# MoE expert phases: the light experts' gated-hidden and w2 stages moved one block later, across the item list and the tensor, scalar and vector engines

A Trainium2 kernel in raw Bass, reviewed for correctness before it was run.

## The reference

~~~python
import jax, jax.numpy as jnp
from jax import lax
import numpy as np
D_MODEL = 1024
BATCH = 1
SEQ = 256
DEPTH = 2
N_MEM = 256
BRANCH_WIDTH = 512
N_BRANCH = 3
MLA_HEADS = 8
MLA_NOPE = 64
MLA_ROPE = 32
MLA_QK = MLA_NOPE + MLA_ROPE
MLA_V = BRANCH_WIDTH // MLA_HEADS
Q_RANK = 384
KV_RANK = 256
ROPE_THETA = 10000.0
Q_BLOCK = 128
SG_CHUNK = 128
SG_GROUPS = 4
SG_WIDTH = BRANCH_WIDTH
X_HEADS = 4
X_HEAD_DIM = BRANCH_WIDTH // X_HEADS
D_FF = 2688
N_EXPERTS = 8
TOP_K = 2
D_FF_EXPERT = 3584
N_DENSE = (DEPTH + 1) // 2
N_MOE = DEPTH // 2
EPS = 1e-6
P_DQ = Q_RANK
P_DKV = KV_RANK
P_KR = MLA_ROPE
P_SG = 2 * SG_WIDTH
P_XQ = X_HEADS * X_HEAD_DIM
P_GATE = N_BRANCH * D_MODEL
P_TOTAL = P_DQ + P_DKV + P_KR + P_SG + P_XQ + P_GATE
SPLITS = [P_DQ, P_DQ + P_DKV, P_DQ + P_DKV + P_KR, P_DQ + P_DKV + P_KR + P_SG,
          P_DQ + P_DKV + P_KR + P_SG + P_XQ]
kernel_name = 'hybrid_mla_sgmlp_mem_moe_encoder'
def rmsnorm(x, g):
    xf = x.astype(jnp.float32)
    y = xf * lax.rsqrt(jnp.mean(xf * xf, axis=-1, keepdims=True) + EPS)
    return (y * g.astype(jnp.float32)).astype(x.dtype)
def rope(t, positions):
    r = t.shape[-1]
    inv_freq = 1.0 / (ROPE_THETA ** (jnp.arange(0, r, 2, dtype=jnp.float32) / r))
    ang = positions.astype(jnp.float32)[..., None] * inv_freq
    cos = jnp.cos(ang)[:, :, None, :]
    sin = jnp.sin(ang)[:, :, None, :]
    tf = t.astype(jnp.float32)
    t1, t2 = tf[..., : r // 2], tf[..., r // 2:]
    out = jnp.concatenate([t1 * cos - t2 * sin, t1 * sin + t2 * cos], axis=-1)
    return out.astype(t.dtype)
def mla_branch(c_q_raw, c_kv_raw, k_r_raw, positions, g_q, g_kv, w_uq, w_uk, w_uv):
    b, s, _ = c_q_raw.shape
    c_q = rmsnorm(c_q_raw, g_q)
    q = (c_q @ w_uq).reshape(b, s, MLA_HEADS, MLA_QK)
    q = jnp.concatenate([q[..., :MLA_NOPE], rope(q[..., MLA_NOPE:], positions)], axis=-1)
    q = q * (MLA_QK ** -0.5)
    c_kv = rmsnorm(c_kv_raw, g_kv)
    k_nope = (c_kv @ w_uk).reshape(b, s, MLA_HEADS, MLA_NOPE)
    v = (c_kv @ w_uv).reshape(b, s, MLA_HEADS, MLA_V)
    k_rope = rope(k_r_raw[:, :, None, :], positions)
    k = jnp.concatenate([k_nope, jnp.broadcast_to(k_rope, (b, s, MLA_HEADS, MLA_ROPE))], axis=-1)
    qb = q.reshape(b, s // Q_BLOCK, Q_BLOCK, MLA_HEADS, MLA_QK).transpose(1, 0, 2, 3, 4)
    def attend(q_blk):
        sc = jnp.einsum('bqhd,bkhd->bhqk', q_blk, k).astype(jnp.float32)
        pr = jax.nn.softmax(sc, axis=-1).astype(v.dtype)
        return jnp.einsum('bhqk,bkhd->bqhd', pr, v)
    o = lax.map(attend, qb)
    return o.transpose(1, 0, 2, 3, 4).reshape(b, s, MLA_HEADS * MLA_V)
def spatial_gating_branch(z, g_v, w_s, b_s):
    b, s, _ = z.shape
    z = jax.nn.gelu(z)
    u, v = z[..., :SG_WIDTH], z[..., SG_WIDTH:]
    v = rmsnorm(v, g_v)
    vc = v.reshape(b, s // SG_CHUNK, SG_CHUNK, SG_GROUPS, SG_WIDTH // SG_GROUPS)
    sg = jnp.einsum('gij,bnjgc->bnigc', w_s, vc) + b_s.T[None, None, :, :, None]
    return u * sg.reshape(b, s, SG_WIDTH)
def memory_branch(q_raw, mem_n, w_mkv):
    b, s, _ = q_raw.shape
    q = q_raw.reshape(b, s, X_HEADS, X_HEAD_DIM) * (X_HEAD_DIM ** -0.5)
    kv = mem_n @ w_mkv
    m = kv.shape[1]
    k = kv[..., :BRANCH_WIDTH].reshape(b, m, X_HEADS, X_HEAD_DIM)
    v = kv[..., BRANCH_WIDTH:].reshape(b, m, X_HEADS, X_HEAD_DIM)
    sc = jnp.einsum('bshd,bmhd->bhsm', q, k).astype(jnp.float32)
    pr = jax.nn.softmax(sc, axis=-1).astype(v.dtype)
    return jnp.einsum('bhsm,bmhd->bshd', pr, v).reshape(b, s, BRANCH_WIDTH)
def swiglu(h, w1, w3, w2):
    return (jax.nn.silu(h @ w1) * (h @ w3)) @ w2
def moe_swiglu(h, w_router, w1, w3, w2):
    logits = (h @ w_router).astype(jnp.float32)
    top_v, top_i = lax.top_k(logits, TOP_K)
    wts = jax.nn.softmax(top_v, axis=-1)
    combine = jnp.sum(jax.nn.one_hot(top_i, N_EXPERTS, dtype=jnp.float32) * wts[..., None], axis=-2)
    combine = combine.astype(h.dtype)
    out = jnp.zeros_like(h)
    for e in range(N_EXPERTS):
        out = out + combine[..., e:e + 1] * swiglu(h, w1[e], w3[e], w2[e])
    return out
def setup_inputs(seed: int = 0) -> dict:
    key = jax.random.key(seed)
    ks = iter(jax.random.split(key, 40))
    f32 = jnp.float32
    def nrm(shape, fan_in):
        return jax.random.normal(next(ks), shape, f32) * (fan_in ** -0.5)
    def gain(shape):
        return 1.0 + 0.02 * jax.random.normal(next(ks), shape, f32)
    x = jax.random.normal(next(ks), (BATCH, SEQ, D_MODEL), f32)
    mem = jax.random.normal(next(ks), (BATCH, N_MEM, D_MODEL), f32)
    positions = jnp.broadcast_to(jnp.arange(SEQ, dtype=jnp.int32), (BATCH, SEQ))
    return {
        'x': x,
        'mem': mem,
        'positions': positions,
        'g_mix': gain((DEPTH, D_MODEL)),
        'w_in': nrm((DEPTH, D_MODEL, P_TOTAL), D_MODEL),
        'g_q': gain((DEPTH, Q_RANK)),
        'g_kv': gain((DEPTH, KV_RANK)),
        'w_uq': nrm((DEPTH, Q_RANK, MLA_HEADS * MLA_QK), Q_RANK),
        'w_uk': nrm((DEPTH, KV_RANK, MLA_HEADS * MLA_NOPE), KV_RANK),
        'w_uv': nrm((DEPTH, KV_RANK, MLA_HEADS * MLA_V), KV_RANK),
        'g_sg': gain((DEPTH, SG_WIDTH)),
        'w_s': nrm((DEPTH, SG_GROUPS, SG_CHUNK, SG_CHUNK), SG_CHUNK),
        'b_s': gain((DEPTH, SG_GROUPS, SG_CHUNK)),
        'g_mem': gain((D_MODEL,)),
        'w_mkv': nrm((DEPTH, D_MODEL, 2 * BRANCH_WIDTH), D_MODEL),
        'w_br': nrm((DEPTH, N_BRANCH, BRANCH_WIDTH, D_MODEL), BRANCH_WIDTH),
        'b_gate': 0.02 * jax.random.normal(next(ks), (DEPTH, N_BRANCH, D_MODEL), f32),
        'w_out': nrm((DEPTH, D_MODEL, D_MODEL), D_MODEL),
        'g_ffn': gain((DEPTH, D_MODEL)),
        'dense_w1': nrm((N_DENSE, D_MODEL, D_FF), D_MODEL),
        'dense_w3': nrm((N_DENSE, D_MODEL, D_FF), D_MODEL),
        'dense_w2': nrm((N_DENSE, D_FF, D_MODEL), D_FF),
        'w_router': nrm((N_MOE, D_MODEL, N_EXPERTS), D_MODEL),
        'moe_w1': nrm((N_MOE, N_EXPERTS, D_MODEL, D_FF_EXPERT), D_MODEL),
        'moe_w3': nrm((N_MOE, N_EXPERTS, D_MODEL, D_FF_EXPERT), D_MODEL),
        'moe_w2': nrm((N_MOE, N_EXPERTS, D_FF_EXPERT, D_MODEL), D_FF_EXPERT),
        'g_final': gain((D_MODEL,)),
    }
def reference(x, mem, positions, g_mix, w_in, g_q, g_kv, w_uq, w_uk, w_uv, g_sg, w_s, b_s,
              g_mem, w_mkv, w_br, b_gate, w_out, g_ffn, dense_w1, dense_w3, dense_w2,
              w_router, moe_w1, moe_w3, moe_w2, g_final):
    b, s, d = x.shape
    mem_n = rmsnorm(mem, g_mem)
    for l in range(DEPTH):
        h = rmsnorm(x, g_mix[l])
        p = h @ w_in[l]
        c_q, c_kv, k_r, z_sg, q_x, gate_logits = jnp.split(p, SPLITS, axis=-1)
        y_a = mla_branch(c_q, c_kv, k_r, positions, g_q[l], g_kv[l], w_uq[l], w_uk[l], w_uv[l])
        y_b = spatial_gating_branch(z_sg, g_sg[l], w_s[l], b_s[l])
        y_c = memory_branch(q_x, mem_n, w_mkv[l])
        ys = jnp.stack([y_a, y_b, y_c], axis=2)
        yd = jnp.einsum('bsnw,nwd->bsnd', ys, w_br[l])
        gates = jax.nn.sigmoid(gate_logits.reshape(b, s, N_BRANCH, d) + b_gate[l])
        x = x + jnp.sum(gates * yd, axis=2) @ w_out[l]
        h = rmsnorm(x, g_ffn[l])
        if l % 2 == 0:
            j = l // 2
            x = x + swiglu(h, dense_w1[j], dense_w3[j], dense_w2[j])
        else:
            j = l // 2
            x = x + moe_swiglu(h, w_router[j], moe_w1[j], moe_w3[j], moe_w2[j])
    return rmsnorm(x, g_final)
_drawn_inputs = setup_inputs
def setup_inputs(seed=0):
    import zlib
    import numpy as np
    out = dict(_drawn_inputs(seed))
    spreads = {}
    factors = {'g_q': 6.596,
     'g_kv': 5.954,
     'g_sg': 9.946,
     'g_mem': 8.0,
     'b_gate': 4.501,
     'g_final': 7.881,
     'b_s': 7.286,
     'g_ffn': 3.768}
    for name, (base, spread) in spreads.items():
        noise = np.random.default_rng([zlib.crc32(name.encode()), seed]).standard_normal(out[name].shape)
        drawn = base * np.exp(spread * noise) if base else spread * noise
        out[name] = __import__('jax').numpy.asarray(drawn.astype(out[name].dtype))
    for name, factor in factors.items():
        out[name] = (out[name] * factor).astype(out[name].dtype)
    return out
~~~

## The kernel before

This version passed the check below.

Parts that the change does not touch are left out, as marked.

~~~python
import itertools
from contextlib import ExitStack
import numpy as np
import concourse.bass as bass
from concourse import mybir
F32 = mybir.dt.float32
F32R = mybir.dt.float32r
I32 = mybir.dt.int32
U32 = mybir.dt.uint32
ALU = mybir.AluOpType
ACT = mybir.ActivationFunctionType
AX_X = mybir.AxisListType.X
P = 128
CAP = 128
LIGHT = 64
ROLES = "HLHLHLHH"
RAW = 7
MIX_RAW = 3
SPLIT = 3
EARLY = 4
SLOT = 2048
HALF = 512
EPS = 1e-6
TWO_PI = 6.283185307179586
# ... lines 25 to 165 left out
PER_FILL = 18
# ... lines 167 to 194 left out
def build(nc, x, mem, positions, g_mix, w_in, g_q, g_kv, w_uq, w_uk, w_uv, g_sg, w_s, b_s, g_mem,
          w_mkv, w_br, b_gate, w_out, g_ffn, dense_w1, dense_w3, dense_w2, w_router, moe_w1, moe_w3,
          moe_w2, g_final, out):
    DEPTH, D, PT = w_in.shape
    SEQ = x.shape[1]
    QR, KVR = g_q.shape[1], g_kv.shape[1]
    SG = g_sg.shape[1]
    G = w_s.shape[1]
    NBR, BW = w_br.shape[1], w_br.shape[2]
    NOPE, ROPE, H, XH = 64, 32, 8, 4
    QK = NOPE + ROPE
    FD, FE, NE = dense_w1.shape[2], moe_w2.shape[2], moe_w2.shape[1]
    T, KD = SEQ // P, D // P
    KB = BW // P
    FCD, FCM = FD // P, FE // P
    BD, BM = 2, 4
    ND, NM = -(-FCD // BD), FCM // BM
    W = SLOT // KD
    assert T == 2 and KD == 8 and W == 256 and NM * BM == FCM and NM % 2 == 1
    C_KV, C_SG = QR, QR + KVR + ROPE
    C_XQ = C_SG + 2 * SG
    C_GATE = C_XQ + BW
    LAST = NE - 1
    light = [r == "L" for r in ROLES]
    HEAVY = NE - sum(light)
    assert len(ROLES) == NE and SEQ <= LIGHT + 2 * CAP and not light[0] and not light[LAST]
    OVER = 2 * NE
    JOBS = NE + OVER
    QS, XS = QK ** -0.5, (BW // XH) ** -0.5
    steps = mixer_steps(H, XH)
    groups = plan_psum(DEPTH, H, XH, FCD, NM, OVER)
    with ExitStack() as ctx:
        def sb(name, shape, dt=F32):
            return ctx.enter_context(nc.sbuf_tensor(name, shape, dt))
        def sem(name):
            return ctx.enter_context(nc.semaphore(name))
        banks = [ctx.enter_context(nc.psum_tensor(f"bank{i}", [P, HALF], F32)) for i in range(8)]
# ... lines 232 to 333 left out
        rows_by_slot = nc.dram_tensor("rows_by_slot", [JOBS, CAP, D], F32, kind="Internal").ap()
        y_by_slot = nc.dram_tensor("y_by_slot", [NE, CAP, D], F32, kind="Internal").ap()
# ... lines 336 to 341 left out
        pick_f = cT[:, 4, 8 * NE:8 * NE + 2 * T].rearrange("p (n t) -> p n t", n=2)
        def by_slot(rows):
            return rows.rearrange("p (c s) -> p c s", c=BM)
        routed = hn[:, :, :].rearrange("p t c -> p (t c)").rearrange("p (k s) -> p k s", k=KD)
# ... lines 346 to 431 left out
        for l in range(DEPTH):
# ... lines 433 to 461 left out
            if l % 2 == 0:
# ... lines 463 to 466 left out
                for b in range(ND + 1):
                    if b < ND:
                        z = min((b + 1) * BD * P, FD)
                        for name, w in (("w1", dense_w1), ("w3", dense_w3)):
                            piece((name, l, b), RAW, rows(w[j], b * BD * P, z))
                    if b:
                        piece(("w2", l, b - 1), RAW,
                              rows(dense_w2[j], 0, D, (b - 1) * BD * P, min(b * BD * P, FD)))
        E0 = sum(1 for p in pieces if p[3] is not None)
        def e_source(kind, b, half, e):
            if kind == "w2":
                r0 = (b * BM + half * BM // 2) * P
                src = moe_w2[0, :, :, :][e, r0:r0 + BM // 2 * P, :]
                return src.rearrange("(k p) c -> p k c", p=P)
            w = moe_w1 if kind == "w1" else moe_w3
            return w[0, :, b, half, :, :, :][e, :, :, :].rearrange("k p c -> p k c")
        def halves(p, *blocks):
            return [(p, kind, b, half) for kind, b in blocks for half in range(2)]
        def head_items(p):
            return halves(p, ("w1", 0), ("w3", 0))
        def mid_items(p):
            return [i for b in range(1, NM) for i in halves(p, ("w1", b), ("w3", b), ("w2", b - 1))]
        e_items = head_items(0)
        for p in range(NE):
            e_items += mid_items(p) + (head_items(p + 1) if p < LAST else []) + halves(p, ("w2", NM - 1))
        N_E = len(e_items)
        PER_E = N_E // NE
        HEAD = len(head_items(0))
        e_items += head_items("over") + mid_items("over") + halves("over", ("w2", NM - 1))
        nth_item = {key: n for n, key in enumerate(e_items)}
        assert PER_E % RAW == 0 and PER_E % SPLIT == 0 and len(e_items) == N_E + PER_E
        for n in range(HEAD + EARLY):
            piece(("e", DEPTH - 1, n), RAW, e_source(*e_items[n][1:], 0))
        e_base = [16 * sum(len(p[2]) for p in pieces if p[1] == s and p[0][0] != "e") for s in range(RAW)]
        def raw_wait(eng, n):
            s = pieces[n][1]
            eng.wait_ge(raw_in[s], 16 * sum(len(p[2]) for p in pieces[:n + 1] if p[1] == s))
# ... lines 504 to 512 left out
        def reached(eng, name, j=0):
            count, per = marks[name]
            eng.wait_ge(products, count + per * j)
        def full(eng, name, j=0):
            reached(eng, name, j)
# ... lines 518 to 550 left out
        def room(name, after=0):
# ... lines 552 to 564 left out
            return len(split_order)
        def e_room(phase, kind, n):
            limit = marks[phase, kind, n][0]
            start, end = (N_E, N_E + PER_E) if phase == "over" else (0, N_E)
# ... lines 569 to 571 left out
            return i
        def light_block(p, b):
            return sum(light[:p]) * NM + b + 1
        FINAL = ((1, 0, HALF), (1, HALF, D))
        N_ZEROED = JOBS
        block = ctx.enter_context(nc.Block())
        N_CONST = 4
        @block.tensor
        def _(pe):
# ... lines 581 to 658 left out
            for l in range(DEPTH):
# ... lines 660 to 911 left out
                if l % 2 == 0:
                    def up(b_):
                        w1 = weight(("w1", l, b_), KD)
                        last = min(BD, FCD - b_ * BD) - 1
                        for cc in range(last + 1):
# ... lines 917 to 925 left out
                            mark(ins, name, *([("piece", "w3", l, b_)] if cc == last else []))
                    def down(b_):
                        m = min(BD, FCD - b_ * BD)
                        w2 = weight(("w2", l, b_), m)
# ... lines 930 to 942 left out
                    for b_ in range(ND + 1):
                        if b_ < ND:
                            up(b_)
                        if b_:
                            down(b_ - 1)
            l = DEPTH - 1
            pe.wait_ge(router_in, 16)
# ... lines 950 to 984 left out
                mark(ins, ("rows0", l, n))
            keep_clock(("rows0", l, 0), 2)
            pe.wait_ge(sel_ready, 1)
            for n in range(2):
                gather(n)
            def e_mark(ins, phase, n, *names):
                extra = [("piece", "e", DEPTH - 1, n)] if n < HEAD + EARLY else []
                mark(ins, ("item", n), *extra, *[(phase,) + i for i in names])
            def e_part(tile, ready, n, j):
                pe.wait_ge(ready, E0 + n + 1 + PER_E * j)
                k = 2 if e_items[n][1] == "w2" else 4
                return tile[:, (E0 + n) % SPLIT, :].rearrange("p (k c) -> p k c", k=k)
            def is_light(phase):
                return phase != "over" and light[phase]
            def up(phase, kind, b_, j=0, rows=None):
                name = {"w1": "e1", "w3": "e3"}[kind]
                b = claim((phase, name, b_), j)
                for half in range(2):
                    n = nth_item[phase, kind, b_, half]
                    w = e_part(whi, hi_ready, n, j)
                    if is_light(phase):
                        order = [(k, 0) for k in range(4)]
                    elif phase == 0 and b_ == 0:
                        order = [(k, a) for a in range(2) for k in range(4)]
                    else:
                        order = [(k, a) for k in range(4) for a in range(2)]
                    if rows is not None and phase != 0:
                        rows(half)
                    for k, a in order:
                        if rows is not None and phase == 0 and k == 0:
                            rows(half) if a else pe.wait_ge(rows_hi, half + 1)
                        nc.tensor.matmul(b[:, :], hselT[a][:, half, tok(k)], w[:, k, :],
# ... lines 1017 to 1022 left out
            def hidden_T(phase, b_, j=0):
                read(pe, (phase, "e3", b_), j)
                if is_light(phase):
                    read(pe, (phase, "e1", b_))
                    pe.wait_ge(fold_ready, 1)
                b = claim((phase, "eT", b_), j)
                if is_light(phase):
                    for i, src in enumerate((silu_m, g32_m)):
                        for c in range(BM):
                            a = (i * BM + c) * LIGHT
                            ins = nc.tensor.matmul(b[:, a:a + LIGHT], src[:, tok(c)], fold[:, 0:LIGHT],
                                                   start=True, stop=True)
                else:
                    for c in range(BM):
                        ins = nc.tensor.transpose(b[:, tok(c)], g32_m[:, tok(c)], ident[:, :])
                mark(ins, (phase, "eT", b_))
            def down(phase, b_, j=0, halves=(0, 1)):
                if 0 in halves:
                    if is_light(phase):
                        pe.wait_ge(g_lo, light_block(phase, b_))
                    else:
                        read(pe, (phase, "eT", b_), j)
                for half in halves:
                    i = nth_item[phase, "w2", b_, half]
                    last = b_ == NM - 1 and half == 1
                    w = (e_part(whi, hi_ready, i, j), e_part(wlo, lo_ready, i, j))
                    terms = ((0, 0), (0, 1)) if is_light(phase) else ((0, 0), (1, 0), (0, 1))
                    for n in range(2):
                        if b_ == 0 and half == 0:
                            claim((phase, "ey", n), j)
                        for c in range(2):
                            for a, p in terms:
                                ins = nc.tensor.matmul(banks[4 + n][:, :], gated_m[a][:, b_ % 2, tok(2 * half + c)],
                                                       w[p][:, c, n * HALF:(n + 1) * HALF],
                                                       start=(b_ + half + c + a + p == 0), stop=(last and c == 1 and p == 1))
# ... lines 1058 to 1072 left out
            def blocks(phase, j=0):
                for b_ in range(1, NM):
                    up(phase, "w1", b_, j)
                    if b_ == 1 and phase != "over" and phase and light[phase - 1]:
                        fold_result(phase - 1)
                    hidden_T(phase, b_ - 1, j)
                    if phase != "over" and phase < LAST and b_ == NM - 1:
                        pe.wait_ge(slots_moved, 32 * phase + 16)
                        rows_T(phase + 1)
                    up(phase, "w3", b_, j)
                    if phase == LAST and b_ == NM - 1:
                        down(phase, b_ - 1, j, (0,))
                        hidden_T(phase, b_, j)
                        down(phase, b_ - 1, j, (1,))
                    else:
                        down(phase, b_ - 1, j)
                    if phase == LAST and b_ == 2:
                        select_T(phase, j)
            def select_T(phase, j=0):
                pe.wait_ge(sel_ready, (3 if phase == "over" else 2) + j)
                b = claim((phase, "selT", 0), j)
                for t in range(T):
                    ins = nc.tensor.transpose(b[:, tok(t)], sel[:, t, :].bitcast(F32), ident[:, :])
                mark(ins, (phase, "selT", 0))
            def combine(phase, j=0):
                if phase == "over":
                    hidden_T(phase, NM - 1, j)
                    select_T(phase, j)
                down(phase, NM - 1, j)
                read(pe, (phase, "selT", 0), j)
                for n in range(2):
                    read(pe, (phase, "ey", n), j)
                    for t in range(T):
                        b = claim((phase, "scatter", 2 * n + t), j)
                        for a in range(2):
                            ins = nc.tensor.matmul(b[:, :], selT[:, t, :], y_part[a][:, n * HALF:(n + 1) * HALF],
                                                   start=(a == 0), stop=(a == 1))
                        mark(ins, (phase, "scatter", 2 * n + t))
            up(0, "w1", 0, 0, lambda half: read(pe, ("rows0", l, half)))
            up(0, "w3", 0)
            for p in range(NE):
                blocks(p)
                if p < LAST:
                    up(p + 1, "w1", 0, 0, lambda half: read(pe, (p + 1, "rows", half)))
                    hidden_T(p, NM - 1)
                    up(p + 1, "w3", 0)
                    down(p, NM - 1)
            combine(LAST)
            marks["over"] = [count, 0]
            pe.wait_ge(flag_ready, 1)
            overflow = pe.value_load(more[0:1, 0:1], min_val=0, max_val=1)
            with pe.If(overflow > 0):
                before, names = count, set(marks)
                with pe.Fori(0, OVER) as j:
                    pe.wait_ge(slots_moved, 16 * j + 16 * (2 * NE - 1))
                    rows_T("over", j)
                    up("over", "w1", 0, j, lambda half: read(pe, ("over", "rows", half), j))
                    up("over", "w3", 0, j)
                    blocks("over", j)
                    combine("over", j)
                for name in set(marks) - names:
                    marks[name][1] = count - before
                marks["over"][1] = count - before
        @block.sync
        def _(sp):
            last_in = {}
            empties = [rows_by_slot[i] for i in range(1, JOBS)] + [y_by_slot[LAST]]
            assert len(empties) == N_ZEROED
            to_zero = {}
            for i, empty in enumerate(empties):
                to_zero.setdefault((("w1", "w3")[i % 2], 0, 2 + i // 2 % (ND - 2)), []).append(empty)
            def wait_slot(slot, scratch):
                if slot in last_in:
# ... lines 1146 to 1148 left out
                    else:
                        sp.wait_ge(lo_ready, old[3] + 1)
                if scratch is not None:
                    read(sp, ("o", scratch, T - 1))
            for t in range(T):
                sp.dma_start(hn[:, t, :], mem[0, t * P:(t + 1) * P, :]).then_inc(mem_in[t], 16)
            for n, (key, slot, parts, n_split) in enumerate(pieces):
                if key == ("mv", 0, 1):
                    sp.dma_start(x_sb[:, :, :], x[0].rearrange("(t p) c -> p t c", p=P)).then_inc(x_in, 16)
                if key == ("out", DEPTH - 1, 0, 0):
                    reached(sp, ("ms", DEPTH - 1, XH - 1))
                    sp.dma_start(gain_row, g_ffn[DEPTH - 1].partition_broadcast(P)).then_inc(gain_row_in, 16)
                wait_slot(slot, stage(key) if slot >= MIX_RAW and n_split is not None else None)
                offset = 0
                for src in parts:
# ... lines 1164 to 1271 left out
        def _(act):
# ... lines 1273 to 1486 left out
                ins.then_inc(rows_hi, 1)
            n_done = HEAD + EARLY
            def e_hi(end, j=0):
                nonlocal n_done
                for n in range(n_done, end):
                    act.wait_ge(raw_in[n % RAW], e_base[n % RAW] + 16 * (n // RAW + 1) + 16 * (PER_E // RAW) * j)
                    if N_E <= n < N_E + SPLIT:
                        reached(act, "over", j)
                    else:
                        reached(act, ("item", n - SPLIT), j)
                    nc.scalar.activation(whi[:, (E0 + n) % SPLIT, :], raw[:, n % RAW, :], ACT.Copy).then_inc(hi_ready, 1)
                n_done = max(n_done, end)
            def is_light(phase):
                return phase != "over" and light[phase]
            def e_silu(phase, b_, j=0):
                b = full(act, (phase, "e1", b_), j)
                g = groups[phase, "e3", b_]
                act.wait_ge(bank_free[g.bank], g.use - 1 + g.per * j)
                free(nc.scalar.activation(silu_m, b[:, :], ACT.Copy if is_light(phase) else ACT.Silu), (phase, "e1", b_))
            def silu_folded(p, b_):
                b = full(act, (p, "eT", b_))
                nc.scalar.activation(silu_t, b[:, 0:BM * LIGHT], ACT.Silu).then_inc(silu_t_ready, 1)
            def hidden_hi(phase, b_, j=0):
                if is_light(phase):
                    read(act, (phase, "eT", b_))
                    nc.scalar.activation(by_slot(gated_m[0][:, b_ % 2, :])[:, :, 0:LIGHT],
                                         gated_t.rearrange("p (c s) -> p c s", c=BM), ACT.Copy).then_inc(g_hi, 1)
                    return
                b = full(act, (phase, "eT", b_), j)
                nc.scalar.activation(gated_m[0][:, b_ % 2, :], b[:, :], ACT.Copy).then_inc(g_hi, 1)
            def rows_hi_part(phase, j=0):
                for n in range(2):
                    b = full(act, (phase, "rows", n), j)
                    if is_light(phase):
                        ins = nc.scalar.activation(by_slot(hselT[0][:, n, :])[:, :, 0:LIGHT],
                                                   by_slot(b[:, :])[:, :, 0:LIGHT], ACT.Copy)
                    else:
                        ins = nc.scalar.activation(hselT[0][:, n, :], b[:, :], ACT.Copy)
                    ins.then_inc(rows_hi, 1)
            def store_result(p):
                if light[p]:
                    for n in range(2):
                        b = full(act, (p, "yf", n))
                        free(nc.scalar.activation(y_slot[:, n * HALF:(n + 1) * HALF], b[:, :], ACT.Copy), (p, "yf", n))
                    for n in range(2):
                        read(act, (p, "yf", n))
                else:
                    for n in range(2):
                        read(act, (p, "ey", n))
                act.dma_start(y_by_slot[p], y_slot).then_inc(slots_moved, 16)
            def blocks(phase, j=0):
                for b_ in range(1, NM):
                    e_hi(e_room(phase, "e1", b_), j)
                    if is_light(phase):
                        e_hi(e_room(phase, "eT", b_ - 1), j)
                        silu_folded(phase, b_ - 1)
                    e_silu(phase, b_, j)
                    if b_ == 1 and phase != "over" and phase and light[phase - 1]:
                        store_result(phase - 1)
                    if phase != "over" and phase < LAST and b_ == 4:
                        act.wait_ge(dispatched, 16 * 2 * T)
                        if phase:
                            reached(act, (phase, "rows", 1))
                        act.dma_start(row_in_slot, rows_by_slot[phase + 1]).then_inc(slots_moved, 16)
                    e_hi(e_room(phase, "eT", b_ - 1), j)
                    hidden_hi(phase, b_ - 1, j)
                    if phase == LAST and b_ == 3:
                        select_T(phase, j)
            def select_T(phase, j=0):
                b = full(act, (phase, "selT", 0), j)
                free(nc.scalar.activation(selT.rearrange("p t s -> p (t s)"), b[:, 0:T * P], ACT.Copy), (phase, "selT", 0))
            def combine(phase, j=0):
                end = N_E + PER_E if phase == "over" else N_E
                e_hi(min(e_room(phase, "eT", NM - 1), end - 1), j)
                hidden_hi(phase, NM - 1, j)
                if phase == "over":
                    select_T(phase, j)
                e_hi(end, j)
                for n in range(2):
                    b = full(act, (phase, "ey", n), j)
                    nc.scalar.activation(y_part[0][:, n * HALF:(n + 1) * HALF], b[:, :], ACT.Copy).then_inc(ey_hi, 1)
            hi_parts(room((0, "e1", 0)))
            e_silu(0, 0)
            hi_parts(len(split_order))
            for p in range(NE - 1):
                blocks(p)
                e_hi(e_room(p, "e3", NM - 1))
                reached(act, (p, "e3", NM - 1))
                rows_hi_part(p + 1)
                e_hi(e_room(p + 1, "e1", 0))
                if light[p]:
                    e_hi(e_room(p, "eT", NM - 1))
                    silu_folded(p, NM - 1)
                e_silu(p + 1, 0)
                e_hi(e_room(p, "eT", NM - 1))
                hidden_hi(p, NM - 1)
                e_hi(e_room(p, "ey", 0))
                act.wait_ge(slots_moved, 32 * p + 16)
                for n in range(2):
                    b = full(act, (p, "ey", n))
                    free(nc.scalar.activation(y_slot[:, n * HALF:(n + 1) * HALF], b[:, :], ACT.Copy), (p, "ey", n))
                if not light[p]:
                    store_result(p)
            act.wait_ge(flag_ready, 1)
            overflow = act.value_load(more[0:1, 0:1], min_val=0, max_val=1)
            blocks(LAST)
            combine(LAST)
            for n in range(4):
                read(act, (LAST, "scatter", n))
                half_square(n % 2, n // 2)
            with act.If(overflow > 0):
                with act.Fori(0, OVER) as j:
# ... lines 1599 to 1601 left out
                    n_done = N_E
                    e_hi(e_room("over", "e1", 0), j)
                    e_silu("over", 0, j)
                    blocks("over", j)
# ... lines 1606 to 1612 left out
        def _(dve):
# ... lines 1614 to 1619 left out
            V = nc.vector
# ... lines 1621 to 1629 left out
            def row_scales(i):
                dve.wait_ge(squares, N_SQ[i])
                halves = sumsq[:, 6:10].rearrange("p (t n) -> p t n", t=T)
                link(V.tensor_tensor(nr[:, 0, 6:8], halves[:, :, 0], halves[:, :, 1], ALU.add))
                means(6, 8, nr[:, 0, 6:8], D)
                inv_sqrt(6, 8)
            n_lo = 0
            def lo_parts(m_end):
                nonlocal n_lo
                for m in range(n_lo, m_end):
# ... lines 1640 to 1642 left out
                    V.tensor_tensor(wlo[:, m % SPLIT, 0:size], raw[:, pieces[n][1], 0:size],
                                    whi[:, m % SPLIT, 0:size].bitcast(F32), ALU.subtract).then_inc(lo_ready, 1)
                n_lo = max(n_lo, m_end)
            def normalise(i):
# ... lines 1647 to 1678 left out
            MAGIC = 12582912.0
# ... lines 1680 to 1696 left out
            for l in range(DEPTH):
# ... lines 1698 to 1792 left out
                link(V.tensor_copy(yT[0][:, 0, :, :], uT))
                V.tensor_tensor(yT[1][:, 0, :, :], uT, yT[0][:, 0, :, :].bitcast(F32), ALU.subtract).then_inc(yb_ready, 1)
                lo_parts(room(("q", l, 1, 1)))
                def rotate(t, dst, src, heads):
# ... lines 1797 to 1813 left out
                def gate_merge(n, half, t):
                    nonlocal gated
                    name = ("br", l, n, half, t)
                    gated += 1
                    dve.wait_ge(tanh_ready, gated)
                    b = full(dve, name)
                    total = hn[:, t, half * HALF:(half + 1) * HALF]
# ... lines 1821 to 2017 left out
            link(V.tensor_reduce(pos_e, pairs_e, AX_X, ALU.add))
            link(V.tensor_scalar(cap_e, order_e, float(HEAVY), float(LIGHT - CAP), ALU.is_ge, ALU.mult))
            link(V.tensor_scalar(cap_e, cap_e, float(CAP), None, ALU.add))
            link(V.tensor_tensor(hits_e, iota_e[:, :].unsqueeze(2).broadcast_to(square_e),
# ... lines 2022 to 2028 left out
            link(V.scalar_tensor_tensor(out=excess, in0=pos_e, scalar=-float(CAP), in1=cap_e, op0=ALU.mult,
                                        op1=ALU.subtract))
            link(V.scalar_tensor_tensor(out=excess, in0=iota_e[:, :], scalar=2.0 * CAP, in1=excess, op0=ALU.mult,
                                        op1=ALU.add))
# ... lines 2033 to 2039 left out
            link(V.tensor_reduce(slot_f[:, :, :], spot[:, :, :, :], AX_X, ALU.add))
            V.tensor_scalar(pick_f, slot_f[:, :, :], float(LAST * CAP), None, ALU.min)
            link(V.tensor_copy(slot_i[:, :, :], slot_f[:, :, :]))
            V.tensor_copy(pick_i[:, :, :], pick_f).then_inc(slots_known, 1)
            link(V.tensor_tensor(excess, load, cap_e, ALU.subtract))
            link(V.tensor_reduce(most[:, 0:1], excess, AX_X, ALU.max))
            V.tensor_scalar(more[:, :], most[:, 0:1], 0.0, None, ALU.is_gt).then_inc(flag_ready, 1)
            dve.wait_ge(gain_row_in, 16)
            for t in range(T):
                V.scalar_tensor_tensor(out=rows_out[:, t, :], in0=x_sb[:, t, :], scalar=rin[:, 6 + t:7 + t],
                                       in1=gain_row, op0=ALU.mult, op1=ALU.mult).then_inc(rows_scaled, 1)
            n_done = HEAD + EARLY
            def e_lo(end, j=0):
                nonlocal n_done
                for n in range(n_done, end):
                    s = (E0 + n) % SPLIT
                    dve.wait_ge(hi_ready, E0 + n + 1 + PER_E * j)
                    V.tensor_tensor(wlo[:, s, :], raw[:, n % RAW, :], whi[:, s, :].bitcast(F32),
                                    ALU.subtract).then_inc(lo_ready, 1)
                n_done = max(n_done, end)
            def is_light(phase):
                return phase != "over" and light[phase]
            def hidden(phase, b_, j=0):
                b = full(dve, (phase, "e3", b_), j)
                if is_light(phase):
                    free(V.tensor_copy(g32_m, b[:, :]), (phase, "e3", b_))
                    return
                read(dve, (phase, "e1", b_), j)
                free(V.tensor_tensor(g32_m, silu_m, b[:, :], ALU.mult), (phase, "e3", b_))
            def hidden_lo(phase, b_, j=0):
                end = N_E + PER_E if phase == "over" else N_E
                last = phase in (LAST, "over") and b_ == NM - 1
                e_lo(min(e_room(phase, "eT", b_), end - 1 if last else end), j)
                b = full(dve, (phase, "eT", b_), j)
                count = NM * (NE if phase == "over" else phase) + b_ + 1 + NM * j
                if is_light(phase):
                    dve.wait_ge(silu_t_ready, light_block(phase, b_))
                    free(V.tensor_tensor(gated_t, silu_t, b[:, BM * LIGHT:2 * BM * LIGHT], ALU.mult), (phase, "eT", b_))
                    dve.wait_ge(g_hi, count)
                    part = by_slot(gated_m[0][:, b_ % 2, :])
                    V.tensor_tensor(part[:, :, LIGHT:2 * LIGHT], gated_t.rearrange("p (c s) -> p c s", c=BM),
                                    part[:, :, 0:LIGHT].bitcast(F32), ALU.subtract).then_inc(g_lo, 1)
                    return
                dve.wait_ge(g_hi, count)
                part = [v[:, b_ % 2, :] for v in gated_m]
                free(V.tensor_tensor(part[1], b[:, :], part[0].bitcast(F32), ALU.subtract), (phase, "eT", b_))
            def rows_lo(phase, j=0):
                for n in range(2):
                    b = full(dve, (phase, "rows", n), j)
                    dve.wait_ge(rows_hi, (2 * NE if phase == "over" else 2 * phase) + n + 1 + 2 * j)
                    if is_light(phase):
                        part = by_slot(hselT[0][:, n, :])
                        ins = V.tensor_tensor(part[:, :, LIGHT:2 * LIGHT], by_slot(b[:, :])[:, :, 0:LIGHT],
                                              part[:, :, 0:LIGHT].bitcast(F32), ALU.subtract)
                    else:
                        ins = V.tensor_tensor(hselT[1][:, n, :], b[:, :], hselT[0][:, n, :].bitcast(F32), ALU.subtract)
                    free(ins, (phase, "rows", n))
            def add_picked(t, n):
# ... lines 2098 to 2102 left out
            def last_choice():
                for t in range(T):
                    link(V.tensor_scalar(comb[:, t, :], hot[:, 0, t, :], gap[:, 3, t:t + 1], None, ALU.mult))
                    link(V.scalar_tensor_tensor(out=comb[:, t, :], in0=hot[:, 1, t, :], scalar=gap[:, 2, t:t + 1],
                                                in1=comb[:, t, :], op0=ALU.mult, op1=ALU.add))
                link(V.tensor_scalar(hit_last, pos_e, float(LAST), None, ALU.is_equal))
                for n, src in enumerate((rk, comb[:, :, :])):
                    link(V.tensor_tensor(spot[:, n, :, :], src, hit_last.unsqueeze(1).broadcast_to([P, T, NE]), ALU.mult))
                link(V.tensor_reduce(cur[:, :, :], spot[:, :, :, :], AX_X, ALU.add))
                select()
            def blocks(phase, j=0):
                for b_ in range(1, NM):
                    e_lo(e_room(phase, "e1", b_), j)
                    hidden_lo(phase, b_ - 1, j)
                    e_lo(e_room(phase, "e3", b_), j)
                    if phase != "over" and phase < LAST and b_ == NM - 1:
                        rows_lo(phase + 1)
                    hidden(phase, b_, j)
                    if phase == LAST and b_ == 1:
                        last_choice()
                    if phase == LAST and 2 <= b_ <= 5:
                        add_picked(b_ % T, (b_ - 2) // T)
            def combine(phase, j=0):
                hidden_lo(phase, NM - 1, j)
                e_lo(N_E + PER_E if phase == "over" else N_E, j)
                for n in range(2):
                    b = full(dve, (phase, "ey", n), j)
                    dve.wait_ge(ey_hi, (2 if phase == "over" else 0) + n + 1 + 2 * j)
                    part = [v[:, n * HALF:(n + 1) * HALF] for v in y_part]
                    free(V.tensor_tensor(part[1], b[:, :], part[0].bitcast(F32), ALU.subtract), (phase, "ey", n))
                dve.wait_ge(x_summed, 2 * T)
                for n in range(2):
                    for t in range(T):
                        name = (phase, "scatter", 2 * n + t)
                        b = full(dve, name, j)
                        xs = x_sb[:, t, n * HALF:(n + 1) * HALF]
                        free(V.scalar_tensor_tensor(out=xs, in0=b[:, :], scalar=cur[:, 1, t:t + 1], in1=xs,
                                                    op0=ALU.mult, op1=ALU.add), name)
            lo_parts(room((0, "e3", 0)))
            hidden(0, 0)
            lo_parts(len(split_order))
            for p in range(NE - 1):
                blocks(p)
                e_lo(e_room(p + 1, "e1", 0))
                hidden_lo(p, NM - 1)
                e_lo(e_room(p + 1, "e3", 0))
                hidden(p + 1, 0)
            dve.wait_ge(flag_ready, 1)
            overflow = dve.value_load(more[0:1, 0:1], min_val=0, max_val=1)
            blocks(LAST)
            combine(LAST)
            with dve.If(overflow > 0):
                dve.wait_ge(squares, N_SQ[-1])
                beyond = rank[:, :, :].rearrange("p t (e q) -> p t e q", q=2)
                share = comb_over[:, :, :].rearrange("p t (e q) -> p t e q", q=2)
                for q in range(2):
                    V.scalar_tensor_tensor(out=beyond[:, :, :, q], in0=cap_e.unsqueeze(1).broadcast_to([P, T, NE]),
                                           scalar=-1.0, in1=rk, op0=ALU.mult, op1=ALU.add).then_inc(beyond_ready, 1)
                    V.tensor_copy(share[:, :, :, q], comb[:, :, :]).then_inc(beyond_ready, 1)
                dve.wait_ge(beyond_ready, 4)
# ... lines 2163 to 2165 left out
                with dve.Fori(0, OVER) as j:
# ... lines 2167 to 2174 left out
                    n_done = N_E
                    e_lo(e_room("over", "e1", 0), j)
                    e_lo(e_room("over", "e3", 0), j)
                    hidden("over", 0, j)
                    blocks("over", j)
# ... lines 2180 to 2182 left out
            for n in range(2):
                read(dve, (LAST, "scatter", 2 * n))
            V.tensor_tensor(hn[:, 0, :], x_sb[:, 0, :], gf_row, ALU.mult).then_inc(row_inv, 1)
            row_scales(-1)
# ... lines 2187 to 2190 left out
_INS = ['x', 'mem', 'positions', 'g_mix', 'w_in', 'g_q', 'g_kv', 'w_uq', 'w_uk', 'w_uv', 'g_sg', 'w_s',
# ... lines 2192 to 2197 left out
def kernel(**inputs):
# ... lines 2199 to 2202 left out
    for name in _INS:
# ... lines 2204 to 2206 left out
        args.append(nc.dram_tensor(f"in_{name}", a.shape, mybir.dt.from_np(a.dtype), kind="ExternalInput").ap())
    args.append(nc.dram_tensor("out", inputs["x"].shape, F32, kind="ExternalOutput").ap())
# ... lines 2209 to 2211 left out
~~~

## The change

In the light expert phases the w2 product of a block waited on a long chain: transpose and fold, silu, multiply, hi copy, lo subtract. The change runs that product two blocks behind the w1/w3 products instead of one, so the chain is hidden behind another block of matmuls. The weight stream `e_items` is reordered to match. The scalar and vector engines split the old per-block work into an early half (`silu_folded`, `gated`) and a late half (`hidden_hi`, `gated_lo`). Heavy and overflow phases keep their order.

~~~diff
--- before.py
+++ after.py
@@ -479,17 +479,23 @@
                 src = moe_w2[0, :, :, :][e, r0:r0 + BM // 2 * P, :]
                 return src.rearrange("(k p) c -> p k c", p=P)
             w = moe_w1 if kind == "w1" else moe_w3
             return w[0, :, b, half, :, :, :][e, :, :, :].rearrange("k p c -> p k c")
+        def is_light(phase):
+            return phase != "over" and light[phase]
         def halves(p, *blocks):
             return [(p, kind, b, half) for kind, b in blocks for half in range(2)]
         def head_items(p):
             return halves(p, ("w1", 0), ("w3", 0))
         def mid_items(p):
-            return [i for b in range(1, NM) for i in halves(p, ("w1", b), ("w3", b), ("w2", b - 1))]
+            lag = 2 if is_light(p) else 1
+            return [i for b in range(1, NM)
+                    for i in halves(p, ("w1", b), ("w3", b), *([("w2", b - lag)] if b >= lag else []))]
+        def tail_items(p):
+            return halves(p, *([("w2", NM - 2)] if is_light(p) else []), ("w2", NM - 1))
         e_items = head_items(0)
         for p in range(NE):
-            e_items += mid_items(p) + (head_items(p + 1) if p < LAST else []) + halves(p, ("w2", NM - 1))
+            e_items += mid_items(p) + (head_items(p + 1) if p < LAST else []) + tail_items(p)
         N_E = len(e_items)
         PER_E = N_E // NE
         HEAD = len(head_items(0))
         e_items += head_items("over") + mid_items("over") + halves("over", ("w2", NM - 1))
@@ -993,10 +999,8 @@
             def e_part(tile, ready, n, j):
                 pe.wait_ge(ready, E0 + n + 1 + PER_E * j)
                 k = 2 if e_items[n][1] == "w2" else 4
                 return tile[:, (E0 + n) % SPLIT, :].rearrange("p (k c) -> p k c", k=k)
-            def is_light(phase):
-                return phase != "over" and light[phase]
             def up(phase, kind, b_, j=0, rows=None):
                 name = {"w1": "e1", "w3": "e3"}[kind]
                 b = claim((phase, name, b_), j)
                 for half in range(2):
@@ -1083,10 +1087,12 @@
                     if phase == LAST and b_ == NM - 1:
                         down(phase, b_ - 1, j, (0,))
                         hidden_T(phase, b_, j)
                         down(phase, b_ - 1, j, (1,))
-                    else:
+                    elif not is_light(phase):
                         down(phase, b_ - 1, j)
+                    elif b_ > 1:
+                        down(phase, b_ - 2)
                     if phase == LAST and b_ == 2:
                         select_T(phase, j)
             def select_T(phase, j=0):
                 pe.wait_ge(sel_ready, (3 if phase == "over" else 2) + j)
@@ -1115,8 +1121,10 @@
                 if p < LAST:
                     up(p + 1, "w1", 0, 0, lambda half: read(pe, (p + 1, "rows", half)))
                     hidden_T(p, NM - 1)
                     up(p + 1, "w3", 0)
+                    if light[p]:
+                        down(p, NM - 2)
                     down(p, NM - 1)
             combine(LAST)
             marks["over"] = [count, 0]
             pe.wait_ge(flag_ready, 1)
@@ -1495,10 +1503,8 @@
                     else:
                         reached(act, ("item", n - SPLIT), j)
                     nc.scalar.activation(whi[:, (E0 + n) % SPLIT, :], raw[:, n % RAW, :], ACT.Copy).then_inc(hi_ready, 1)
                 n_done = max(n_done, end)
-            def is_light(phase):
-                return phase != "over" and light[phase]
             def e_silu(phase, b_, j=0):
                 b = full(act, (phase, "e1", b_), j)
                 g = groups[phase, "e3", b_]
                 act.wait_ge(bank_free[g.bank], g.use - 1 + g.per * j)
@@ -1537,9 +1543,11 @@
             def blocks(phase, j=0):
                 for b_ in range(1, NM):
                     e_hi(e_room(phase, "e1", b_), j)
                     if is_light(phase):
-                        e_hi(e_room(phase, "eT", b_ - 1), j)
+                        if b_ > 1:
+                            hidden_hi(phase, b_ - 2)
+                        e_hi(e_room(phase, "eT", b_ - 1))
                         silu_folded(phase, b_ - 1)
                     e_silu(phase, b_, j)
                     if b_ == 1 and phase != "over" and phase and light[phase - 1]:
                         store_result(phase - 1)
@@ -1548,9 +1556,10 @@
                         if phase:
                             reached(act, (phase, "rows", 1))
                         act.dma_start(row_in_slot, rows_by_slot[phase + 1]).then_inc(slots_moved, 16)
                     e_hi(e_room(phase, "eT", b_ - 1), j)
-                    hidden_hi(phase, b_ - 1, j)
+                    if not is_light(phase):
+                        hidden_hi(phase, b_ - 1, j)
                     if phase == LAST and b_ == 3:
                         select_T(phase, j)
             def select_T(phase, j=0):
                 b = full(act, (phase, "selT", 0), j)
@@ -1574,12 +1583,13 @@
                 reached(act, (p, "e3", NM - 1))
                 rows_hi_part(p + 1)
                 e_hi(e_room(p + 1, "e1", 0))
                 if light[p]:
+                    hidden_hi(p, NM - 2)
                     e_hi(e_room(p, "eT", NM - 1))
                     silu_folded(p, NM - 1)
                 e_silu(p + 1, 0)
-                e_hi(e_room(p, "eT", NM - 1))
+                e_hi(e_room(p + 1, "e3", 0) if light[p] else e_room(p, "eT", NM - 1))
                 hidden_hi(p, NM - 1)
                 e_hi(e_room(p, "ey", 0))
                 act.wait_ge(slots_moved, 32 * p + 16)
                 for n in range(2):
@@ -2056,32 +2066,30 @@
                     dve.wait_ge(hi_ready, E0 + n + 1 + PER_E * j)
                     V.tensor_tensor(wlo[:, s, :], raw[:, n % RAW, :], whi[:, s, :].bitcast(F32),
                                     ALU.subtract).then_inc(lo_ready, 1)
                 n_done = max(n_done, end)
-            def is_light(phase):
-                return phase != "over" and light[phase]
             def hidden(phase, b_, j=0):
                 b = full(dve, (phase, "e3", b_), j)
                 if is_light(phase):
                     free(V.tensor_copy(g32_m, b[:, :]), (phase, "e3", b_))
                     return
                 read(dve, (phase, "e1", b_), j)
                 free(V.tensor_tensor(g32_m, silu_m, b[:, :], ALU.mult), (phase, "e3", b_))
+            def gated(p, b_):
+                b = full(dve, (p, "eT", b_))
+                dve.wait_ge(silu_t_ready, light_block(p, b_))
+                free(V.tensor_tensor(gated_t, silu_t, b[:, BM * LIGHT:2 * BM * LIGHT], ALU.mult), (p, "eT", b_))
+            def gated_lo(p, b_):
+                dve.wait_ge(g_hi, NM * p + b_ + 1)
+                part = by_slot(gated_m[0][:, b_ % 2, :])
+                V.tensor_tensor(part[:, :, LIGHT:2 * LIGHT], gated_t.rearrange("p (c s) -> p c s", c=BM),
+                                part[:, :, 0:LIGHT].bitcast(F32), ALU.subtract).then_inc(g_lo, 1)
             def hidden_lo(phase, b_, j=0):
                 end = N_E + PER_E if phase == "over" else N_E
                 last = phase in (LAST, "over") and b_ == NM - 1
                 e_lo(min(e_room(phase, "eT", b_), end - 1 if last else end), j)
                 b = full(dve, (phase, "eT", b_), j)
-                count = NM * (NE if phase == "over" else phase) + b_ + 1 + NM * j
-                if is_light(phase):
-                    dve.wait_ge(silu_t_ready, light_block(phase, b_))
-                    free(V.tensor_tensor(gated_t, silu_t, b[:, BM * LIGHT:2 * BM * LIGHT], ALU.mult), (phase, "eT", b_))
-                    dve.wait_ge(g_hi, count)
-                    part = by_slot(gated_m[0][:, b_ % 2, :])
-                    V.tensor_tensor(part[:, :, LIGHT:2 * LIGHT], gated_t.rearrange("p (c s) -> p c s", c=BM),
-                                    part[:, :, 0:LIGHT].bitcast(F32), ALU.subtract).then_inc(g_lo, 1)
-                    return
-                dve.wait_ge(g_hi, count)
+                dve.wait_ge(g_hi, NM * (NE if phase == "over" else phase) + b_ + 1 + NM * j)
                 part = [v[:, b_ % 2, :] for v in gated_m]
                 free(V.tensor_tensor(part[1], b[:, :], part[0].bitcast(F32), ALU.subtract), (phase, "eT", b_))
             def rows_lo(phase, j=0):
                 for n in range(2):
@@ -2112,12 +2120,17 @@
                 select()
             def blocks(phase, j=0):
                 for b_ in range(1, NM):
                     e_lo(e_room(phase, "e1", b_), j)
-                    hidden_lo(phase, b_ - 1, j)
+                    if not is_light(phase):
+                        hidden_lo(phase, b_ - 1, j)
+                    elif b_ > 1:
+                        gated_lo(phase, b_ - 2)
                     e_lo(e_room(phase, "e3", b_), j)
                     if phase != "over" and phase < LAST and b_ == NM - 1:
                         rows_lo(phase + 1)
+                    if is_light(phase):
+                        gated(phase, b_ - 1)
                     hidden(phase, b_, j)
                     if phase == LAST and b_ == 1:
                         last_choice()
                     if phase == LAST and 2 <= b_ <= 5:
@@ -2143,11 +2156,18 @@
             lo_parts(len(split_order))
             for p in range(NE - 1):
                 blocks(p)
                 e_lo(e_room(p + 1, "e1", 0))
-                hidden_lo(p, NM - 1)
+                if light[p]:
+                    gated_lo(p, NM - 2)
+                else:
+                    hidden_lo(p, NM - 1)
                 e_lo(e_room(p + 1, "e3", 0))
+                if light[p]:
+                    gated(p, NM - 1)
                 hidden(p + 1, 0)
+                if light[p]:
+                    gated_lo(p, NM - 1)
             dve.wait_ge(flag_ready, 1)
             overflow = dve.value_load(more[0:1, 0:1], min_val=0, max_val=1)
             blocks(LAST)
             combine(LAST)
~~~

## The check

The check is the build for the chip, then a run in the instruction-level simulator with its race detector on. The run must end, and the outputs must be finite and agree with the reference within bounds. The ways it can end:

A. it passes
B. a data race: two accesses to the same memory (SBUF, PSUM or DRAM) that nothing orders, a PSUM bank conflict among them
C. a semaphore race: a wait that different increments can meet, or an increment or clear that is not ordered with a wait and can change what the wait sees
D. deadlock or hang: instructions wait on each other for ever, whether the build finds the cycle, the simulator stops, or the run times out
E. NaN or inf turns up in an output or on the way
F. wrong values: finite, but they differ from the reference by more than the check allows
G. a read of memory that was never written or still holds another tile's data, or an access out of bounds
H. the build refuses the kernel: no space, an operand or instruction that the hardware rules do not allow, or a check of the builder such as low-precision accumulation
I. the chip stops the program with an error

## The review, before the run

With `ROLES = "HLHLHLHH"` the light phases are 1, 3 and 5. NM = 7 and LAST = 7 is heavy.

**Item stream against PE order.** A light phase lists w1 b, w3 b, w2 b-2 for b = 1..6, then head(p+1), w2 5, w2 6. PE runs `up w1`, `hidden_T`, `up w3`, `down(b_-2)`, then `up(p+1)` twice, `down(p, NM-2)`, `down(p, NM-1)`. The orders agree. The count is 12+12+10+4+4 = 42, as before, so the PER_E asserts hold. The first eight items are phase 0 and unchanged.

**Counts.** `g_hi` rises for blocks 0..4 in `blocks`, then 5 and 6, so `NM * p + b_ + 1` is exact. `g_lo` and `silu_t_ready` also rise in block order and match `light_block`.

**silu_t (one buffer).** ACT runs `hidden_hi(b_-2)` before `silu_folded(b_-1)`. Its `read(act, (phase, "eT", b_))` waits for the free made by `gated(b_-2)`, the last reader. In the tail, `hidden_hi(p, 5)` precedes `silu_folded(p, 6)`.

**gated_t (one buffer).** DVE runs `gated_lo(b_-2)`, which waits on `g_hi`, before `gated(b_-1)` overwrites it. ACT's read is therefore ordered. DVE's own read in `gated_lo`, followed by the write in `gated`, now has only program order on an in-order engine. Formerly a PE round trip through `g_lo` also covered it. It is a write after a read, not the read after a write that needs a semaphore.

**gated_m (two slots).** `hidden_hi(b)` follows eT b. PE issues `down(b-2)` in iteration b and `hidden_T(b)` in iteration b+1, so the slot is drained. Phase boundaries also hold.

**silu_m and g32_m.** `silu_folded(b-1)` and `gated(b-1)` both wait for eT b-1 before `e_silu(b)` and `hidden(b)` overwrite what PE read.

**Deadlock inside a block.** Let n be the last w1 item of block b. `e_lo(e_room(e3 b))` reaches about n+5 and now precedes `gated(b-1)`. ACT makes those parts at the start of iteration b+1 without needing `gated(b-1)`, so there is no cycle. PE's `down(b-2)` needs `gated_lo(b-2)`, which comes before that `e_lo`.

**Deadlock in the tail.** Let m be the last item of w3 6. The items after it are w2 4 (m+1, m+2), head (m+3..m+6), w2 5 (m+7, m+8) and w2 6 (m+9, m+10). DVE's `e_lo(e_room(p + 1, "e3", 0))` needs hi parts to m+8 before `gated(p, 6)`. ACT's `hidden_hi(p, 6)` waits for that `gated`. The new `e_hi(e_room(p + 1, "e3", 0) if light[p] ...)` supplies m+8 first, so the cycle is avoided. The hi parts of m+9 and m+10 come from the `ey` room, and their lo parts from the next phase's first `e_lo`. `fold_result` still follows the copies to `y_slot`.

**Banks.** ey stays in banks 4 and 5 and is only claimed later. Its predecessor is a heavy phase's freed result, and `yf` still falls between ey(p) and ey(p+1). e3's preceding use cannot be eT b-1, because heavy `e_silu` would then wait on its own later `hidden_hi`.

**Names.** `def gated` rebinds the counter that `gate_merge` uses through `nonlocal`. The def runs after the layer loop, when that counter is finished. `is_light` moves to the enclosing scope before its first use.

**Numerics.** The operations and the accumulation order per bank are the same.

**Least trusted place.** In DVE iteration 6, `rows_lo(phase + 1)` now precedes `gated(phase, 5)`. It would hang if a rows bank followed eT 5 in the hidden bank plan. Six banks remain beside ey, and e1, e3, eT and two rows groups need five, so separate banks are likely. The gated_t program-order overwrite comes second.

A 75%, B 8%, C 1%, D 10%, E 1%, F 2%, G 1%, H 2%, I 0%.

Forecast: A

## The result

The version failed with a data race.

~~~text
RaceCondition: Single-core race (core 0)
WRITE(cT) without proper synchronization with prior op READ(cT) which is DVE instruction #757, but this WRITE is only synchronized with DVE instructions through #755.
Prior Instruction I-16477 : DVE TensorTensor wait:S[g_hi]>=8 out=[dt.float32r@yT_hi_set+64:[[2048, 128], [128, 4], [1, 64]]] in=[dt.float32@cT_set+256:[[1280, 128], [1, 256]], dt.float32@yT_hi_set:[[2048, 128], [128, 4], [1, 64]]] op=AluOpType.subtract  update:S[g_lo]++1
Current Instruction I-16484 : DVE TensorTensor wait:S[silu_t_ready]>=2 out=[dt.float32@cT_set+256:[[1280, 128], [1, 256]]] in=[dt.float32@cT_set:[[1280, 128], [1, 256]], dt.float32@bank2_set+256:[[512, 128], [1, 256]]] op=AluOpType.mult  update:S[bank_free2]++1
~~~

## The repair

A later version passed the same check. Against the failing version:

~~~diff
--- before.py
+++ after.py
@@ -2071,18 +2071,20 @@
                 b = full(dve, (phase, "e3", b_), j)
                 if is_light(phase):
                     free(V.tensor_copy(g32_m, b[:, :]), (phase, "e3", b_))
                     return
                 read(dve, (phase, "e1", b_), j)
                 free(V.tensor_tensor(g32_m, silu_m, b[:, :], ALU.mult), (phase, "e3", b_))
             def gated(p, b_):
                 b = full(dve, (p, "eT", b_))
                 dve.wait_ge(silu_t_ready, light_block(p, b_))
+                if light_block(p, b_) > 1:
+                    dve.wait_ge(g_lo, light_block(p, b_) - 1)
                 free(V.tensor_tensor(gated_t, silu_t, b[:, BM * LIGHT:2 * BM * LIGHT], ALU.mult), (p, "eT", b_))
             def gated_lo(p, b_):
                 dve.wait_ge(g_hi, NM * p + b_ + 1)
                 part = by_slot(gated_m[0][:, b_ % 2, :])
                 V.tensor_tensor(part[:, :, LIGHT:2 * LIGHT], gated_t.rearrange("p (c s) -> p c s", c=BM),
                                 part[:, :, 0:LIGHT].bitcast(F32), ALU.subtract).then_inc(g_lo, 1)
             def hidden_lo(phase, b_, j=0):
                 end = N_E + PER_E if phase == "over" else N_E
                 last = phase in (LAST, "over") and b_ == NM - 1
~~~

## Why

**The pair.** The prior instruction waits for `S[g_hi]>=8` and updates `g_lo`. In `gated_lo`, `NM * p + b_ + 1` is 8 for p = 1, b_ = 0, because NM is 7. The current instruction waits for `S[silu_t_ready]>=2`. In `gated`, `light_block(1, 1)` is 0 * 7 + 1 + 1 = 2. The race is therefore between `gated_lo(1, 0)`, which reads `gated_t` (`cT_set+256`), and `gated(1, 1)`, which overwrites the same 256 columns. Both run on the vector engine in trip b_ = 2 of phase 1. The code places `gated_lo(phase, b_ - 2)` first and `gated(phase, b_ - 1)` after it.

**Why nothing orders them.** `gated(1, 1)` waits for two things.

- It waits for the eT product of block 1 through `full(dve, (p, "eT", b_))`. In trip b_ = 2 the tensor engine issues `up` w1, `hidden_T(phase, b_ - 1)`, `up` w3 and only then `down(phase, b_ - 2)`. The wait `pe.wait_ge(g_lo, light_block(phase, b_))` sits in that `down`. When eT 1 finishes, the tensor engine has not yet waited for `g_lo` of block 0.
- It waits for `silu_t_ready`. On the scalar engine, `silu_folded(1, 1)` follows `hidden_hi(1, 0)` and eT 1. Neither waits for `g_lo`.

The write is thus tied only to vector instructions through #755, and the reader is #757. The `e_lo` call between the two does not appear to help. By its call, it is bounded by the room of e3 block 2, and that product also comes before `down(1, 0)` on the tensor engine.

**Why the old order passed.** In the old code the write to `gated_t` for block 1 came in trip b_ = 2, after eT 1. The tensor engine had already run `down(1, 0)` at the end of trip b_ = 1, and so had waited for `g_lo` to reach 1. The chain `g_lo`, `down`, `hidden_T`, products led back to the vector engine and ordered the read before the write. A second path appears to have run beside it: `hidden(1, 1)` followed that `hidden_lo(1, 0)` in the vector queue, and `hidden_T` for block 1 first waits in `read(pe, (phase, "e3", b_), j)` for what `hidden(1, 1)` frees. The change moved `down` one block later and placed `gated_lo(1, 0)` behind `hidden(1, 1)`, so it removed both links and put nothing in their place.

**The repair.** The only two new lines are in `gated`:

`if light_block(p, b_) > 1:`
`dve.wait_ge(g_lo, light_block(p, b_) - 1)`

For `gated(1, 1)` this waits for `g_lo` ≥ 1, which only the completion of `gated_lo(1, 0)` can supply, so the read has ended before the write. This is a true ordering on the reader's own completion and does more than silence the check. It cannot deadlock, because the increment belongs to an instruction earlier in the same queue. The same holds in the tail, where `gated_lo(p, NM - 2)` stands before `gated(p, NM - 1)`.

For the first block of phases 3 and 5 the wait is met by `gated_lo(p, 6)` of the light phase before. There the tensor engine's `down(p, 6)` had already given the order, so the wait adds nothing. The guard `> 1` skips only the very first light block, which has no earlier `gated_lo`. Nothing else was changed, so the new item order, the tail and the scalar engine's split needed no repair.

**Not settled.** The message does not show which instruction is #755 or which wait ties the write to it. The run stopped at the first pair. That the later blocks of a light phase and its tail had the same gap follows from the code, but no run shows it.

## On a chip

Harm on a chip is not shown. The Trainium skill's page "VectorE: DVE Perf Modes" measures stale data for a same-engine read after a write with no semaphore, and says the per-instruction drain is not a data-visibility fence. It measures nothing for an instruction that overwrites what an earlier instruction on that engine read, so on this evidence only the checker is known to object.

## The review in hindsight

The review found the exact pair and chose another letter. Under gated_t it wrote that the read in `gated_lo` and the write in `gated` have "only program order on an in-order engine", and that "Formerly a PE round trip through `g_lo` also covered it." Both statements are right. The next step went wrong: "It is a write after a read, not the read after a write that needs a semaphore." That assumes the race detector accepts program order on one engine for this kind of pair. The review gave nothing to support the assumption, and the check's wording covers any two accesses that nothing orders.

The printed code hints that the kernel avoids leaning on vector program order alone. The overflow branch makes the vector engine wait for its own increments with `dve.wait_ge(beyond_ready, 4)`, and chains of vector instructions are wrapped in `link`, whose body is left out. Having seen a change leave no semaphore path between two accesses to a single buffer, the review should have ranked B first.

It ranked `rows_lo` before `gated` as the least trusted place. That order stayed in the repaired version, which passed. Its tracing of the item stream, the counts and the tail's deadlock risk was borne out the same way.

## What to carry to other kernels

When a pipeline stage is moved later, list what each semaphore wait in that stage ordered besides its own operand. A round trip through another engine may be all that orders two instructions of one engine on a single-slot buffer. In this run the race detector did not accept queue order alone for a vector-engine write after a vector-engine read of the same bytes. Make the overwriting instruction wait for the reader's own completion increment, as the repair does with `g_lo`.
